# A change to a kernel

A Trainium2 kernel in Tile. Each change is traced through the code before it is run; then its result is given, and at the end why.

## The inputs

From the reference program:

~~~python
D_MODEL = 1024
BATCH = 1
SEQ = 256
DEPTH = 2
DEC_BATCH = 8
DEC_SEQ = 1
PAST_LEN = 1024
PAGE_SIZE = 128
F32 = jnp.float32
RET_HEADS = 4
RET_DK = 128
RET_DV = 128
RET_CHUNK = 128
ROPE_BASE = 10000.0
SSD_HEADS = 16
SSD_HEAD_DIM = 64
SSD_GROUPS = 2
SSD_STATE = 128
SSD_CONV = 4
SSD_CHUNK = 128
SSD_INNER = SSD_HEADS * SSD_HEAD_DIM
SSD_CONV_DIM = SSD_INNER + 2 * SSD_GROUPS * SSD_STATE
SWA_Q_HEADS = 8
SWA_KV_HEADS = 2
SWA_HEAD_DIM = 64
WINDOW = 128
SWA_QBLK = 128
N_BUCKETS = 32
BUCKET_MAX_DIST = 128
D_FF = ((8 * D_MODEL // 3 + 255) // 256) * 256
ALPHA = (2 * DEPTH) ** 0.25
BETA = (8 * DEPTH) ** -0.25
EPS = 1e-5
IN_SIZES = (RET_HEADS * RET_DK, RET_HEADS * RET_DK, RET_HEADS * RET_DV, RET_HEADS * RET_DV,
            SSD_INNER, SSD_CONV_DIM, SSD_HEADS,
            SWA_Q_HEADS * SWA_HEAD_DIM, SWA_KV_HEADS * SWA_HEAD_DIM, SWA_KV_HEADS * SWA_HEAD_DIM,
            3 * D_MODEL)
N_IN = sum(IN_SIZES)
~~~

The reference program's inputs, by name, type and shape:

~~~text
x_prompt: float32 [1, 256, 1024]
x_sample: float32 [8, 1, 1024]
state_ret: float32 [2, 8, 4, 128, 128]
state_ssm: float32 [2, 8, 16, 64, 128]
state_conv: float32 [2, 8, 3, 1536]
cache_swa_k: float32 [2, 8, 128, 2, 64]
cache_swa_v: float32 [2, 8, 128, 2, 64]
w_in: float32 [2, 1024, 8464]
conv_w: float32 [2, 4, 1536]
conv_b: float32 [2, 1536]
dt_bias: float32 [2, 16]
a_log: float32 [2, 16]
d_skip: float32 [2, 16]
ssd_norm_w: float32 [2, 1024]
sinks: float32 [2, 8]
rel_bias: float32 [32, 8]
w_br_ret: float32 [2, 512, 1024]
w_br_ssd: float32 [2, 1024, 1024]
w_br_swa: float32 [2, 512, 1024]
w_out: float32 [2, 1024, 1024]
ln1_g: float32 [2, 1024]
ln1_b: float32 [2, 1024]
ln2_g: float32 [2, 1024]
ln2_b: float32 [2, 1024]
w_ffn_gate: float32 [2, 1024, 2816]
w_ffn_up: float32 [2, 1024, 2816]
w_ffn_down: float32 [2, 2816, 1024]
~~~

## The kernel

This version passes the check below. Parts that the changes do not touch are left out, as marked.

~~~python
import math
from contextlib import ExitStack, nullcontext
import numpy as np
import concourse.bass as bass
import concourse.tile as tile
from concourse import mybir
from concourse._compat import with_exitstack
F32 = mybir.dt.float32
F32R = mybir.dt.float32r
AF = mybir.ActivationFunctionType
ALU = mybir.AluOpType
AX = mybir.AxisListType
PSUM = bass.MemoryType.PSUM
DRAM = bass.MemoryType.DRAM
D = 1024
DEPTH = 2
SEQ = 256
NS = 8
T = SEQ + NS
KB = D // 128
N_IN = 8464
D_FF = 2816
KF = D_FF // 128
ALPHA = (2 * DEPTH) ** 0.25
EPS = 1e-5
PAST = 1024
NEG = -1e30
RSCALE = 128**-0.5
CONV = 1536
QR, KR, VR, GR, ZZ, XBC, DT, QC, KC, GATE = 0, 512, 1024, 1536, 2048, 3072, 4608, 4624, 5136, 5392
def _bucket(dist):
    n, mx = 32, 128
    e = n // 2
    df = np.maximum(dist, 1).astype(np.float32)
    large = e + (np.log(df / np.float32(e)) / np.float32(math.log(mx / e)) * np.float32(n - e)).astype(np.int32)
    return np.where(dist < e, dist, np.minimum(large, n - 1))
def _constants():
    secs = {}
    p = np.arange(128)
    secs["ident"] = np.eye(128)
    secs["ones"] = np.ones((128, 128))
    half = 64
    inv = (10000.0 ** (-np.arange(half) / half)).astype(np.float32)
# ... lines 44 to 79 left out
    off, cols, at = {}, [], 0
# ... lines 81 to 87 left out
_CST, _OFF = _constants()
LOG_GAMMA = [math.log(1.0 - 2.0 ** (-5.0 - h)) for h in range(4)]
class Kern:
    def __init__(self, ctx, tc, a):
        self.ctx, self.tc, self.nc, self.a = ctx, tc, tc.nc, a
        self.last, self.after, self.credit = {}, (), 0
        E = ctx.enter_context
        self.cp = E(tc.tile_pool(name="cp", bufs=1))
        self.xp = E(tc.tile_pool(name="xp", bufs=1))
        self.wp = E(tc.tile_pool(name="wp", bufs=4))
        self.wps, self.nstrip = [self.wp], 0
        self.hp = E(tc.tile_pool(name="hp", bufs=3))
        self.hps, self.nsplit = [self.hp], 0
        self.gp = E(tc.tile_pool(name="gp", bufs=4))
        self.psg = E(tc.tile_pool(name="psg", bufs=4, space=PSUM))
        self.psm = E(tc.tile_pool(name="psm", bufs=4, space=PSUM))
        self.dp = E(tc.tile_pool(name="dp", bufs=2, space=DRAM))
    def mm(self, out, lhsT, rhs, start=True, stop=True):
        return self.nc.tensor.matmul(out, lhsT, rhs, start=start, stop=stop).ins
    def tr(self, out, in_):
        k = in_.shape[0]
        self.nc.tensor.transpose(out, in_, self.c("ident")[:k, :k])
    def c(self, name):
        at, n = _OFF[name]
        return self.cst[:, at : at + n]
    def act(self, out, in_, func=AF.Copy, bias=None, scale=1.0, accum=None):
        kw = {}
        if bias is not None:
            kw["bias"] = bias
        if accum is not None:
            kw["accum_out"] = accum
        i = self.nc.scalar.activation(out=out, in_=in_, func=func, scale=scale, **kw)
        self.last[func] = i.ins
        return i.ins
    def tt(self, out, a, b, op):
        return self.nc.vector.tensor_tensor(out=out, in0=a, in1=b, op=op).ins
    def mul(self, out, a, b):
        self.tt(out, a, b, ALU.mult)
    def add(self, out, a, b):
        self.tt(out, a, b, ALU.add)
    def sub(self, out, a, b):
        self.tt(out, a, b, ALU.subtract)
    def stt(self, out, a, s, b, op0, op1):
        return self.nc.vector.scalar_tensor_tensor(out=out, in0=a, scalar=s, in1=b, op0=op0, op1=op1).ins
    def ts(self, out, a, s1, op0, s2=None, op1=None):
        kw = {"op1": op1} if op1 is not None else {}
        self.nc.vector.tensor_scalar(out=out, in0=a, scalar1=s1, scalar2=s2, op0=op0, **kw)
    def dma(self, out, in_):
        return self.nc.gpsimd.dma_start(out, in_).ins
    def ld(self, out, in_):
        self.nc.sync.dma_start(out, in_)
    def pm(self, name):
        return self.psm.tile([128, 512], F32, tag="m", name=name)
    def pg(self, name):
        return self.psg.tile([128, 512], F32, tag="g", name=name)
    def strip(self, pieces, shape, name):
        pool = self.wps[self.nstrip % len(self.wps)]
        self.nstrip += 1
        t = pool.tile([128, 2048], F32, tag="w", bufs=4 if pool is self.wp else 2, name=name)
# ... lines 147 to 158 left out
    def wsplit(self, raw, shape):
        n = int(np.prod(shape))
        pool = self.hps[self.nsplit % len(self.hps)]
        self.nsplit += 1
        h, l = (pool.tile([128, 1024], F32R, tag=t, bufs=3 if pool is self.hp else 1, name=t) for t in ("wh", "wl"))
        spec = {2: "p (a b) -> p a b", 3: "p (a b c) -> p a b c"}[len(shape)]
        kw = dict(zip("abc", shape))
        kw.pop("abc"[len(shape) - 1])
        hv, lv = h[:, :n].rearrange(spec, **kw), l[:, :n].rearrange(spec, **kw)
        hf = h[:, :n].bitcast(F32).rearrange(spec, **kw)
        with self.tc.high_priority(200):
            self.act(hv, raw)
            self.sub(lv, raw, hf)
        if len(shape) == 3:
            hv = h[:, :n].rearrange("p (a b) -> p a b", a=shape[0])
            lv = l[:, :n].rearrange("p (a b) -> p a b", a=shape[0])
        return hv, lv
    def mm3(self, ps, wh, wl, xh, xl, first, last):
        self.mm(ps, wh, xh, first, False)
        self.mm(ps, wh, xl, False, False)
        self.mm(ps, wl, xh, False, last)
    def xsplit(self, h, l, src):
        self.act(h, src)
        self.sub(l, src, h.bitcast(F32))
    def gemm(self, w, x, ps, first=True, last=True):
        wh, wl = w
        n = len(x)
        for k in range(n):
            self.mm3(ps, wh[:, k], wl[:, k], x[k][0], x[k][1], first and k == 0, last and k == n - 1)
    def gemm_kouter(self, ws, x, pss):
        n = len(x)
        for k in range(n):
            for (wh, wl), ps in zip(ws, pss):
                self.mm3(ps, wh[:, k], wl[:, k], x[k][0], x[k][1], k == 0, k == n - 1)
    def load_x(self):
        nc, a, cp = self.nc, self.a, self.cp
        keep = _OFF["onehot"][0]
        self.cst = cp.tile([128, keep], F32, name="cst")
        nc.sync.dma_start(self.cst[:, 0:128], a["cst"][:, 0:128])
        self.xb = [self.xp.tile([128, KB, T + 2], F32R, name=f"x{c}") for c in "hl"]
        self.xw = [tuple(t[:, k] for t in self.xb) for k in range(KB)]
        self.x = [(h[:, :T], lo[:, :T]) for h, lo in self.xw]
        xt = [self.T4("xt")[:, :D] for _ in range(2)]
        xs = self.T4("xts")[:NS, :D]
        nc.sync.dma_start(xt[0], a["x_prompt"][0, 0:128])
        nc.sync.dma_start(xt[1], a["x_prompt"][0, 128:256])
        nc.sync.dma_start(xs, a["x_sample"][:, 0])
        bias = self.bias_table()
        next(bias)
        self.queue.append(bias)
        for k in range(KB):
            if k == KB - 1:
                self.pump(1)
            ps = self.pm("ps_x")
            for c in range(2):
                self.tr(ps[:, c * 128 : (c + 1) * 128], xt[c][:, k * 128 : (k + 1) * 128])
            self.tr(ps[:, SEQ:T], xs[:, k * 128 : (k + 1) * 128])
            self.xsplit(*self.x[k], ps[:, :T])
        self.eps = cp.tile([128, 2], F32, name="eps")
        self.neg = cp.tile([128, 128], F32R, name="neg")
        self.alpha = [cp.tile([128, 128], F32R, name=f"al{c}") for c in "hl"]
        h, lo = self.alpha
        self.act(h, self.c("ident"), scale=ALPHA)
        self.stt(lo, self.c("ident"), ALPHA, h.bitcast(F32), ALU.mult, ALU.subtract)
        nc.vector.memset(self.neg.bitcast(F32), -1.0 / 128)
        nc.vector.memset(self.eps[:, 0:1], EPS)
        nc.vector.memset(self.eps[:, 1:2], 4.0 * EPS)
    def load_const(self):
        nc, a = self.nc, self.a
        keep = _OFF["onehot"][0]
        nc.sync.dma_start(self.cst[:, 128:], a["cst"][:, 128:keep])
        self.par = [None] * DEPTH
    def params(self, l):
        nc, a, cp = self.nc, self.a, self.cp
        rows = self.T2("par_rows")[:100, :128]
        q = nc.sync.dma_start
        q(rows[0:48], a["conv_w"][l].rearrange("t (b c) -> (t b) c", c=128))
        q(rows[48:60], a["conv_b"][l].rearrange("(b c) -> b c", c=128))
        for n, nm in enumerate(("ln1_g", "ln1_b", "ln2_g", "ln2_b", "ssd_norm_w")):
            q(rows[60 + 8 * n : 68 + 8 * n], a[nm][l].rearrange("(b c) -> b c", c=128))
        ps = self.pm("ps_par")
        self.tr(ps[:, :100], rows)
        t = cp.tile([128, 100], F32, name=f"par{l}")
        self.act(t[:, :60], ps[:, :60], scale=0.5)
        self.act(t[:, 60:], ps[:, 60:100])
        hd = cp.tile([128, 16 + 16 + 8 + 8], F32, name=f"head{l}")
        q(hd[:, 0:16], a["dt_bias"][l].partition_broadcast(128))
        q(hd[:, 16:32], a["a_log"][l].partition_broadcast(128))
        for s in range(2):
            q(
                hd[s * 64 : s * 64 + 64, 32:40],
                a["d_skip"][l].rearrange("(h s) -> s h", s=2)[s].partition_broadcast(64),
            )
        q(hd[:, 40:48], a["sinks"][l].partition_broadcast(128))
        self.act(hd[:, 16:32], hd[:, 16:32], AF.Exp)
        self.par[l] = (t, hd)
    def bias_table(self):
        nc, a = self.nc, self.a
        keep = _OFF["onehot"][0]
        cs0 = self.T2("cs0")[:, : _CST.shape[1] - keep]
        nc.sync.dma_start(cs0, a["cst"][:, keep:])
        oh, sel = cs0[:32, 0:129], cs0[:8, 129:257]
        rb = self.S([32, 8], "rb")
        nc.sync.dma_start(rb, a["rel_bias"])
        row = self.T2("brow")[:8, :385]
        nc.gpsimd.memset(row[:, :383], NEG)
        nc.sync.dma_start(row[:, 383:385], a["sinks"].rearrange("l h -> h l"))
        yield
        ps = self.pm("ps_rb")
        self.mm(ps[:8, :129], rb, oh)
        nc.vector.tensor_copy(out=row[:, 127:256], in_=ps[:8, :129])
        self.bias_s = self.cp.tile([128, 131], F32, name="bias_s")
        ps = self.pm("ps_bs")
        self.mm(ps[:, :129], sel, row[:, 127:256])
        self.mm(ps[:, 129:131], sel, row[:, 383:385])
        self.act(self.bias_s, ps[:, :131])
        self.bias = self.dp.tile([8, 128, 383], F32, name="bias")
        self.ld(self.bias, row[:, :383].unsqueeze(1).to_broadcast([8, 128, 383]))
        yield
    def ln_start(self, l, which):
        self.lnp = self.par[l][0], 60 + 16 * which
        par, g0 = self.lnp
        gb = par[:, g0 : g0 + 16].rearrange("p (b k) -> p k b", b=2)
        h, lo = (t[:, :, T : T + 2] for t in self.xb)
        self.nc.vector.tensor_copy(out=h, in_=gb)
        self.sub(lo, gb, h.bitcast(F32))
        with self.tc.issue_after(self.last[AF.Tanh]):
            self.act(self.rs[:, 0:1], self.eps[:, 0:1], AF.Sqrt)
    def residual(self, m, ps, sums, final=False):
        z, (h, lo) = self.z, self.x[m]
        par, g0 = self.lnp
        if final and m == KB - 1:
            self.sq7 = self.gp.tile([128, T], F32, tag="t", name="sq")
            self.act(z[m], ps)
            self.act(self.sq7, z[m], AF.Square)
            self.add(self.s1, self.s1, z[m])
            self.act(z[m], z[m], AF.Copy, scale=par[:, g0 + m : g0 + m + 1])
            self.pvar = self.pm("ps_var")
            self.by_token(self.pvar, sums, self.c("ones")[:, 0:1], stop=False)
            return
        self.stt(z[m], h.bitcast(F32), ALPHA, ps, ALU.mult, ALU.add)
        self.stt(z[m], lo.bitcast(F32), ALPHA, z[m], ALU.mult, ALU.add)
        if m == 0:
            self.z0 = self.gp.tile([128, T], F32R, tag="z0", bufs=1, name="z0")
            self.act(self.z0, z[0])
            pc = self.pm("ps_c")
            self.shift(pc[:, :T], True)
            self.add(z[0], z[0], pc[:, :T])
            if final:
                self.s1 = self.gp.tile([128, T], F32, tag="s1", bufs=1, name="s1")
                self.act(self.s1, z[0])
        elif m == 1:
            if not final:
                self.s1 = self.gp.tile([128, T], F32, tag="s1", bufs=1, name="s1")
            self.add(self.s1, self.s1 if final else z[0], z[1])
        else:
            self.add(self.s1, self.s1, z[m])
        if sums is not None:
            sq = sums if m == 0 else self.gp.tile([128, T], F32, tag="t", name="sq")
            self.act(sq, z[m], AF.Square)
            if m:
                self.add(sums, sums, sq)
        else:
            if m == 0:
                self.pvar = self.pm("ps_var")
            sq = self.gp.tile([128, T], F32, tag="t", name="sq")
            self.act(sq, z[m], AF.Square)
            self.mm(self.pvar[:, :T], self.c("ones"), sq, m == 0, m == KB - 1)
        g = par[:, g0 + m : g0 + m + 1]
        if final:
            self.act(z[m], z[m], AF.Copy, scale=g)
        else:
            self.act(h, z[m], AF.Copy, scale=g)
            self.stt(lo, z[m], g, h.bitcast(F32), ALU.mult, ALU.subtract)
    def shift(self, ps, first=False):
        self.mm(ps, self.neg, self.z0, first, True)
    def ln_stats(self, sums=None):
        gp = self.gp
        if sums is not None:
            self.pvar = self.pm("ps_var")
            self.mm(self.pvar[:, :T], self.c("ones"), sums)
        ps = self.pm("ps_mu")
        self.mu_mm = self.mm(ps[:, :T], self.c("ones"), self.s1)
        nmu = self.nmu = gp.tile([128, T], F32, tag="s1", bufs=1, name="nmu")
        r = self.rstd = gp.tile([128, T], F32, tag="z0", bufs=1, name="rstd")
        v = self.pvar[:, :T]
        self.act(r, ps[:, :T], AF.Square, scale=1.0 / D)
        self.act(nmu, ps[:, :T], scale=-1.0 / D)
        self.stt(v, v, 1.0 / D, r, ALU.mult, ALU.subtract)
        self.rsqrt(r, v, 1.0, 0)
        with self.tc.issue_after(self.last[AF.Sqrt]):
            self.act(self.rs[:, 0:1], self.eps[:, 0:1], AF.Tanh)
    def ln_finish(self):
        par, g0 = self.lnp
        for k0 in range(0, KB, 2):
            zb = self.zt[:, k0 * T : (k0 + 2) * T].rearrange("p (k t) -> p k t", k=2)
            self.add(zb, zb, self.nmu.unsqueeze(1).to_broadcast([128, 2, T]))
            split = k0 in (6,)
            if split:
                self.mul(zb, zb, self.rstd.unsqueeze(1).to_broadcast([128, 2, T]))
            for k in (k0, k0 + 1):
                z, (h, lo) = self.z[k], self.x[k]
                g, b = (par[:, o + k : o + k + 1] for o in (g0, g0 + 8))
                if split:
                    self.act(h, z, AF.Identity, bias=b, scale=g)
                    i = self.act(z, z, AF.Identity, bias=b, scale=g)
                else:
                    self.stt(z, z, g, self.rstd, ALU.mult, ALU.mult)
                    i = self.act(h, z, AF.Identity, bias=b)
                    j = self.stt(lo, z, b, h.bitcast(F32), ALU.add, ALU.subtract)
            if split:
                h, lo = (t[:, k0 : k0 + 2, :T] for t in self.xb)
                j = self.tt(lo, zb, h.bitcast(F32), ALU.subtract)
        self.normed = i, j
    def unnormed(self, w, after=True):
        ps = self.pg("ps_z")
        with self.tc.issue_after(self.mu_mm) if after else nullcontext():
            self.gemm(w, self.xw, ps[:, : T + 2])
        wc = self.gp.tile([128, 2], F32, tag="wc", bufs=4, name="wc")
        v = self.gp.tile([128, T], F32, tag="t", name="v")
        self.act(wc, ps[:, T : T + 2])
        self.stt(v, self.nmu, wc[:, 0:1], ps[:, :T], ALU.mult, ALU.add)
        self.mul(v, v, self.rstd)
        self.act(v, v, AF.Identity, bias=wc[:, 1:2])
        return v
    def rsqrt(self, out, v, scale, eps):
        self.act(out, v, AF.Sqrt, bias=self.eps[:, eps : eps + 1], scale=scale)
        self.nc.vector.reciprocal(out=out, in_=out)
    def pump(self, n):
        self.credit = self.credit % 1 + n
        while self.credit >= 1 and self.queue:
            g = self.queue[0]
            try:
                with ExitStack() as es:
                    for i in self.after:
                        es.enter_context(self.tc.issue_after(i))
                    next(g)
            except StopIteration:
                self.queue.pop(0)
            self.credit -= 1
    def drain(self, g):
        while g in self.queue:
            self.pump(1)
    def layer(self, l):
        a, tc = self.a, self.tc
        self.rs = self.gp.tile([128, 8], F32, tag="rs", bufs=1, name="rs")
        self.queue = []
        with ExitStack() as es:
            self.mx = es.enter_context(tc.tile_pool(name=f"mx_{l}", bufs=1, reuse_waits="tile"))
            self.st = self.mx
            self.mixers(l)
        with ExitStack() as es:
            self.fp = es.enter_context(tc.tile_pool(name=f"fp_{l}", bufs=1, reuse_waits="tile"))
            self.st = self.fp
            self.hps, self.nsplit = [self.hp] * 3 + [self.fp] * 1, 0
            self.ffn(l)
            self.hps, self.nsplit = [self.hp], 0
    def slot(self, tag, cols, bufs, name, dt=F32):
        return self.mx.tile([128, cols], dt, tag=tag, bufs=bufs, name=name)
    def E8(self, name):
        return self.xp.tile([128, 8 * T], F32, tag="e8", bufs=2, name=name)
    def E4(self, name):
        return self.slot("e4", 4 * T, 3, name)
    def E2(self, name):
        return self.slot("e2", 2 * T, 1, name)
    def E1(self, name):
        return self.slot("e1", T, 4, name)
    def T8(self, name, dt=F32):
        return self.slot("t8", 8 * T, 3, name, dt)
    def T4(self, name):
        return self.slot("t4", 4 * T, 3, name)
    def T2(self, name):
        return self.slot("t2", 2 * T, 6, name)
    def T1(self, name):
        return self.slot("t1", T, 4, name)
    def ST(self, name):
        return self.slot("stg", 512, 2, name)
    def SI(self, name):
        return self.st.tile([128, 4 * T], F32, tag="in", bufs=2, name=name)
    def SO(self, name):
        return self.st.tile([128, 4 * T], F32, tag="out", bufs=2, name=name)
    def S(self, shape, name, tag=None):
        return self.mx.tile(shape, F32, tag=tag or name, bufs=1, name=name)
    def win(self, l, c0, n):
        return self.a["w_in"][l][:, c0 : c0 + n].rearrange("(k p) c -> p k c", p=128)
    def mixers(self, l):
# ... lines 445 to 447 left out
        def unit(raw, u):
            w = self.wsplit(ucol(raw, u), (8, 128))
            ps = self.pg("ps_u")
            self.gemm(w, self.x, ps[:, :T])
            return ps
        def units(c0, n, name, done, kouter=False, unnormed=False):
            for i in range(0, n, 2):
                raw = self.strip([(0, 128, self.win(l, c0 + i * 128, 256))], (8, 256), name)
# ... lines 456 to 459 left out
                if kouter and i == 0:
                    ws = [self.wsplit(ucol(raw, u), (8, 128)) for u in range(2)]
                    pss = [self.pg("ps_u") for _ in range(2)]
                    self.gemm_kouter(ws, self.x, [p[:, :T] for p in pss])
                    for u in range(2):
# ... lines 465 to 476 left out
        for i in range(2):
# ... lines 478 to 485 left out
            for u in range(2):
# ... lines 487 to 490 left out
                else:
                    ps = self.pg("ps_u")
                    self.gemm(w, self.x, ps[:, :T])
                self.act(qc[:, t * T : (t + 1) * T], ps[:, :T])
# ... lines 495 to 502 left out
        put = lambda u, ps: self.act(vr[:, u * T : (u + 1) * T], ps[:, :T])
        units(VR, 2, "w_v", put, False, l > 0)
        if l > 0:
            self.ln_finish()
# ... lines 507 to 513 left out
        wd = self.hp.tile([128, 1024], F32R, tag="wh", name="wd")
# ... lines 515 to 518 left out
        self.sub(wd3[:, :, 16:32], rd, wdf[:, :, 0:16])
        ps = self.pg("ps_dt")
        for k in range(KB):
            self.mm(ps[:, :T], wd3[:, k], self.x[k][0], k == 0, False)
            self.mm(ps[:, :T], wd3[:, k], self.x[k][1], False, k == KB - 1)
        dtf = self.S([32, T], "dtf")
        self.act(dtf, ps[:32, :T])
# ... lines 526 to 541 left out
        def br(s, between=None):
            self.branch(l, 0, 4, lambda s: [(0, 128, half(wr, s))], ret, lambda: self.rhl, (s,), between)
        def gate_y(m, ps):
            zt = self.E1("zt")
            self.silu2(zt, ps[:, :T])
            xm = xs[:, m * T : (m + 1) * T]
            self.mul(xm, xm, zt)
        def finish(g):
            for m in range(4 * g, 4 * g + 4, 2):
                while self.heads < 2 * m + 4:
                    self.pump(1)
                units(ZZ + m * 128, 2, "w_z", lambda u, ps: gate_y(m + u, ps))
            norm = self.ssd_norm(l, g)
            self.queue.append(norm)
            return norm
# ... lines 557 to 571 left out
        for m in range(KB):
            h, lo = mh[:, m * T : (m + 1) * T], ml[:, m * T : (m + 1) * T]
            self.act(h, mix[m], scale=0.5)
            self.stt(lo, mix[m], 0.5, h.bitcast(F32), ALU.mult, ALU.subtract)
            mx.append((h, lo))
        self.ln_start(l, 0)
        wo = a["w_out"][l].rearrange("(k p) c -> p k c", p=128)
        for s in range(4):
            raw = self.strip([(0, 128, wo[:, :, s * 256 : s * 256 + 256])], (8, 256), "w_o")
            for u in range(2):
                w = self.wsplit(ucol(raw, u), (8, 128))
                ps = self.pg("ps_o")
                m = 2 * s + u
                self.gemm(w, mx, ps[:, :T], last=m == 0)
# ... lines 586 to 591 left out
    def branch(self, l, gi, kk, load, gen, hl, parts=(0, 1), between=None):
# ... lines 593 to 597 left out
        for s in parts:
            ths = []
            for i in range(2):
                graw = self.strip([(0, 128, self.win(l, GATE + gi * 1024 + (2 * s + i) * 256, 256))], (8, 256), "w_gate")
                for u in range(2):
                    w = self.wsplit(graw[:, :, u * 128 : (u + 1) * 128], (8, 128))
                    ps = self.pg("ps_gate")
                    self.gemm(w, self.x, ps[:, :T])
                    th = self.gp.tile([128, T], F32, tag="th", bufs=5, name="th")
# ... lines 607 to 614 left out
            for u in range(0, 4, per):
# ... lines 616 to 621 left out
                for v in range(per):
                    m = s * 4 + u + v
                    ps = self.pg("ps_br")
                    wv = tuple(q[:, :, v * 128 : (v + 1) * 128] for q in w)
                    self.gemm(wv, x, ps[:, :T])
                    if first:
                        self.stt(self.mix[m], ths[u + v], 1.0, ps[:, :T], ALU.add, ALU.mult)
                    else:
                        t = self.gp.tile([128, T], F32, tag="t", name="brt")
# ... lines 631 to 633 left out
    def silu2(self, out, ps):
        th = self.gp.tile([128, T], F32, tag="t", name="th2")
        self.act(th, ps, AF.Tanh, scale=0.5)
        self.stt(out, th, 1.0, ps, ALU.add, ALU.mult)
    def rope(self, out, ps):
        sw, t = self.E1("sw"), self.E1("rt")
        self.act(sw[0:64], ps[64:128, :T])
        self.act(sw[64:128], ps[0:64, :T])
        self.mul(t, ps[:, :T], self.c("cos"))
        self.mul(sw, sw, self.c("sin"))
        self.add(out, t, sw)
# ... lines 645 to 648 left out
        ps = self.pm("ps_conv")
# ... lines 650 to 663 left out
    def conv(self, l, m, ps, out):
        par = self.par[l][0]
        acc, th = self.E1("cacc"), self.E1("cth")
        self.act(acc, ps[:, :T], AF.Identity, bias=par[:, 48 + m : 49 + m], scale=par[:, 36 + m : 37 + m])
        self.act(self.craw[:, :, m], ps[:, 253:256])
        self.act(self.craws[:, :, m], ps[:, 256:264])
        for s in range(1, 4):
            w = par[:, (3 - s) * 12 + m : (3 - s) * 12 + m + 1]
            self.stt(acc[:, s:256], ps[:, 0 : 256 - s], w, acc[:, s:256], ALU.mult, ALU.add)
        self.add(acc[:, 256:264], acc[:, 256:264], self.spre[:, m])
        self.act(th, acc, AF.Tanh)
        self.stt(out, th, 1.0, acc, ALU.add, ALU.mult)
    def ssd_decay(self, l, dtf):
# ... lines 677 to 679 left out
        ps = self.pm("ps_dt")
# ... lines 681 to 707 left out
        ps = self.pm("ps_cs")
        self.mm(ps[:, 0:32], self.c("mask")[:, :128], da[:, :32])
        self.mm(ps[:, 32:64], self.c("ones"), da[:, :32])
        cs, ncs = self.S([128, 64], "cs"), self.S([128, 32], "ncs")
        self.act(cs, ps[:, :64])
# ... lines 713 to 719 left out
        ps = self.pm("ps_cst")
# ... lines 721 to 723 left out
        scr = self.dp.tile([32, 128], F32, tag="scr_cs", name="scr_cs")
# ... lines 725 to 728 left out
        ps = self.pm("ps_pk")
# ... lines 730 to 738 left out
        dd = self.dd = self.gp.tile([128, 2, 8, NS], F32, tag="dd", bufs=1, name="dd")
# ... lines 740 to 742 left out
    def ssd(self, l):
# ... lines 744 to 747 left out
        B = lambda g: bc[:, g * T : (g + 1) * T]
        C = lambda g: bc[:, (2 + g) * T : (3 + g) * T]
        dt, dw, ncs, ce, scr = self.decay
        dd = self.dd
        ps = self.pm("ps_craw")
# ... lines 753 to 760 left out
        xd = self.xd = self.gp.tile([128, 8, NS], F32, tag="xd", bufs=1, name="xd")
        self.mul(xd, xs3[:, :, SEQ:T], dd[:, 0])
        yield
        ps = self.pm("ps_bct")
# ... lines 765 to 768 left out
        scb = self.scb = self.dp.tile([NS, 512], F32, tag="scr_bc", name="scr_bc")
# ... lines 770 to 773 left out
        ps = self.pm("ps_cbs")
        self.mm(ps[:, :16], self.c("ones"), cbp.rearrange("p g b -> p (g b)"))
        self.act(cbs.rearrange("p g b -> p (g b)"), ps[:, :16])
        bt = self.T2("btok")[:, :512]
        ps = self.pm("ps_bt")
# ... lines 779 to 790 left out
        for s in range(2):
            xw = self.T4("xw")
            for c in range(2):
# ... lines 794 to 802 left out
                yield
            ps = self.pm("ps_st")
            for m in range(4):
                for c in range(2):
# ... lines 807 to 823 left out
        def load_state(b):
            s0, bb = self.SI("s0")[:, :1024], self.T1("cb")[:, :256]
            self.ld(
                s0.rearrange("p (m n) -> p m n", m=8),
                a["state_ssm"][l, b].rearrange("(m two) p n -> (two p) m n", two=2),
            )
            self.ld(bb, scb[b, 256:512].partition_broadcast(128))
            loaded.append((s0, bb))
# ... lines 832 to 898 left out
    def ssd_norm(self, l, g):
# ... lines 900 to 904 left out
        for m in range(4 * g, 4 * g + 4):
            xm = xs[:, m * T : (m + 1) * T]
            sq = self.T1("ysq")
            self.act(sq, xm, AF.Square)
            if acc is None:
                acc = sq
            else:
                self.add(acc, acc, sq)
        ps = self.pm("ps_rms")
        self.mm(ps[:, :T], self.c("ones"), acc)
        r = self.T1("yr")
        self.rsqrt(r, ps[:, :T], 1.0 / 512, 1)
# ... lines 917 to 925 left out
    def swa(self, l):
# ... lines 927 to 932 left out
        ps = self.pm("ps_ct")
# ... lines 934 to 937 left out
        ps = self.pm("ps_cts")
# ... lines 939 to 941 left out
        self.act(kvs, ps[:NS, :256])
        for src, dst, new, o in ((256, "o_k_p", "o_k_s", 0), (128, "o_v_p", "o_v_s", 128)):
            self.dma(a[dst][l, 0].rearrange("w g d -> w (g d)"), tok[:, src : src + 128])
            self.dma(a[new][l][:, 127].rearrange("b g d -> b (g d)"), kvs[:, o : o + 128])
        yield
# ... lines 947 to 959 left out
        for t in range(4):
            pss = [self.pm("ps_sc") for _ in range(2)]
            for j, n in ((0, 128), (128, 256)):
                for half in range(2):
                    P = slice(half * 64, half * 64 + 64)
                    self.mm(pss[half][:, j : j + n], qc3[P, t, j : j + 128], kT[P, 0:n])
            o = t * 384
            for ps, lg, bias in zip(pss, lgs, biases):
                self.stt(lg[:, o : o + 128], ps[:, :128], 0.125, bias[:, t, 128:256], ALU.mult, ALU.add)
                self.stt(lg[:, o + 128 : o + 384], ps[:, 128:384], 0.125, bias[:, t], ALU.mult, ALU.add)
            yield
        for half in range(2):
# ... lines 972 to 994 left out
            P = slice(half * 64, half * 64 + 64)
# ... lines 996 to 1007 left out
            self.mm(pos[0][P], tok[:, half * 64 : half * 64 + 64], pT[0])
            self.mm(pos[1][P], tok[:, half * 64 : half * 64 + 64], pT[1], True, False)
            self.mm(pos[1][P], tok[:, 128 + half * 64 : 192 + half * 64], pT[2], False, True)
            yield
        for c in range(2):
# ... lines 1013 to 1033 left out
        for k in range(2):
            s = slice(4 * k, 4 * k + 4)
            for half in range(2):
                P = slice(half * 64, half * 64 + 64)
# ... lines 1038 to 1046 left out
        ps = self.pm("ps_ss")
        for b in range(NS):
            P = slice(b % 4 * 32, b % 4 * 32 + 32)
            self.mm(ps[P, 0:128], qz3[:, b], KT3[:, b], b < 4, b > 3)
        self.mm(ps[:, 128:129], qn, self.c("ones")[:, 0:1])
        lg = self.S([128, 129], "lgs", "lgs")
        self.stt(lg, ps[:, :129], 0.125, self.bias_s[:, :129], ALU.mult, ALU.add)
# ... lines 1054 to 1065 left out
        ps = self.pm("ps_pp")
# ... lines 1067 to 1077 left out
        ps = self.pm("ps_so")
        self.mm(ps[:, 0:128], ndt, kvs[:, 128:256], True, False)
        for b in range(NS):
            P = slice(b % 4 * 32, b % 4 * 32 + 32)
            self.mm(ps[P, 0:128], qz3[:, b], vc3[:, b], False, b > 3)
        so = qn
        self.act(so, ps[:, 0:128])
# ... lines 1085 to 1087 left out
        for half in range(2):
            P = slice(half * 64, half * 64 + 64)
            src = heads[P, half * 4 : half * 4 + 4, 0:2]
            hv, lv = (x[P, :, SEQ:T].rearrange("p t (k j) -> p t k j", k=2) for x in (ch, cl))
            self.act(hv, src)
            self.sub(lv, src, hv.bitcast(F32))
        yield
    def ret(self, l):
# ... lines 1096 to 1112 left out
        ps = self.pm("ps_vs")
# ... lines 1114 to 1117 left out
        scv = self.scv = self.dp.tile([NS, 512], F32, tag="scr_v", name="scr_v")
        self.ld(scv, vs)
        ps = self.pm("ps_rs")
# ... lines 1121 to 1130 left out
        def load_state(h):
            s0 = self.SI("rs0")[:, :1024]
            self.ld(s0.rearrange("p (b v) -> p b v", b=8), a["state_ret"][l][:, h].rearrange("b k v -> k b v"))
            loaded.append(s0)
        load_state(0)
        po = [self.pm("ps_ro0"), self.pm("ps_ro1")]
        for h in range(4):
# ... lines 1138 to 1145 left out
            self.mm(po[0][:, q], s[:, 0:128], vt[:, q])
            self.mm(po[1][:, q], s[:, 128:256], vt[:, q], True, False)
            self.mm(po[1][:, q], s[:, 256:384], vt[:, 512 + h * 128 : 640 + h * 128], False, True)
            yield
        qpad = self.T4("qpadr")[:, :1024]
# ... lines 1151 to 1154 left out
        for h in range(4):
# ... lines 1156 to 1158 left out
            for b in range(NS):
                t = h * 8 + b
                P = slice(b % 4 * 32, b % 4 * 32 + 32)
# ... lines 1162 to 1168 left out
        self.ks = self.gp.tile([128, 32], F32, tag="ks", bufs=1, name="ks")
        nc.vector.tensor_copy(out=col(self.ks), in_=qk3[:, 4:8, SEQ:T])
        os, sq = self.S([128, 32], "os"), self.S([128, 32], "osq")
        self.mul(col(sq), qs, col(self.ks))
        ps = self.pm("ps_qkv")
        self.mm(ps[:, 0:32], self.c("ones"), sq)
        self.stt(col(sq), col(ps[:, 0:32]), RSCALE, vs3, ALU.mult, ALU.mult)
        self.tr(ps[:, 96:224], so)
        quad = lambda x: x.rearrange("p (i j) -> p i j", j=4)
        self.mul(
            quad(os), ps[:, 96:228].rearrange("p (j i) -> p i j", j=4)[:, 0:32:4], quad(self.c("gamma"))
        )
        self.add(os, os, sq)
        self.mm(ps[:, 32:64], self.c("ones"), os)
        self.stt(os, ps[:, 32:64], -1.0 / 128, os, ALU.mult, ALU.add)
        self.mul(sq, os, os)
        self.mm(ps[:, 64:96], self.c("ones"), sq)
        yield
        bs, mv = self.S([128, 8, 6], "rbs"), self.S([128, 8, 2], "rmv")
# ... lines 1188 to 1199 left out
        on, nb = self.T4("on"), self.S([128, 8], "nb")
# ... lines 1201 to 1226 left out
    def caches(self, l, after):
        a = self.a
        with self.tc.issue_after(after):
            self.dma(a["o_conv_s"][l][:, 0:2], a["state_conv"][l][:, 1:3])
            for src, dst in (("cache_swa_k", "o_k_s"), ("cache_swa_v", "o_v_s")):
                self.dma(a[dst][l][:, 0:127], a[src][l][:, 1:128])
    def ssm_update(self, l):
        a, dd, xd = self.a, self.dd, self.xd
        def load(b):
            s0, bb = self.SI("s0")[:, :1024], self.fp.tile([128, 256], F32, tag="bb", bufs=2, name="bb")
            self.ld(
                s0.rearrange("p (m n) -> p m n", m=8),
                a["state_ssm"][l, b].rearrange("(m two) p n -> (two p) m n", two=2),
            )
            self.ld(bb, self.scb[b, 0:256].partition_broadcast(128))
            return s0, bb
# ... lines 1243 to 1251 left out
                self.stt(sd[:, q], bb[:, (m // 4) * 128 : (m // 4) * 128 + 128], xd[:, m, b : b + 1], sd[:, q], ALU.mult, ALU.add)
                if m == 3:
                    yield
            last = self.dma(
                a["o_ssm_s"][l, b].rearrange("(m two) p n -> (two p) m n", two=2),
                sd.rearrange("p (m n) -> p m n", m=8),
            )
            yield
        self.caches(l, last)
    def ret_update(self, l):
        a, scv = self.a, self.scv
        def load(h):
            s0 = self.SI("rs0")[:, :1024]
            vb = self.fp.tile([128, 1024], F32, tag="vb", bufs=1, name="vb")
            self.ld(s0.rearrange("p (b v) -> p b v", b=8), a["state_ret"][l][:, h].rearrange("b k v -> k b v"))
            self.ld(
                vb.rearrange("p (b v) -> p b v", b=8),
                bass.AP(tensor=scv.tensor, offset=scv.offset + h * 128, ap=[[0, 128], [512, 8], [1, 128]]),
            )
            return s0, vb
        for h in range(4):
            s0, vb = load(h)
            sn = self.SO("rsn")[:, :1024]
            self.act(sn, s0, AF.Copy, scale=math.exp(LOG_GAMMA[h]))
            for b in range(NS):
                q = slice(b * 128, (b + 1) * 128)
                self.stt(sn[:, q], vb[:, q], self.ks[:, h * 8 + b : h * 8 + b + 1], sn[:, q], ALU.mult, ALU.add)
                if b == 3:
                    yield
            self.dma(a["o_ret_s"][l][:, h].rearrange("b k v -> k b v"), sn.rearrange("p (b v) -> p b v", b=8))
            yield
    def ffn(self, l):
        a, gp = self.a, self.gp
        wg = a["w_ffn_gate"][l].rearrange("(k p) c -> p k c", p=128)
        wu = a["w_ffn_up"][l].rearrange("(k p) c -> p k c", p=128)
        hh = [self.fp.tile([128, T], F32R, name=f"fh{l}_{f}") for f in range(KF)]
        hl = [self.fp.tile([128, T], F32R, name=f"fl{l}_{f}") for f in range(KF)]
        self.queue.append(self.ssm_update(l))
        self.queue.append(self.ret_update(l))
        for s in range(0, KF, 2):
            cs = slice(s * 128, (s + 2) * 128)
            rg = self.strip([(0, 128, wg[:, :, cs])], (8, 256), "w_fg")
            ru = self.strip([(0, 128, wu[:, :, cs])], (8, 256), "w_fu")
            for u in range(2):
                f = s + u
                uc = slice(u * 128, (u + 1) * 128)
                w1, w2 = self.wsplit(rg[:, :, uc], (8, 128)), self.wsplit(ru[:, :, uc], (8, 128))
                if f < 4:
                    pg, pu = self.unnormed(w1, f > 0), self.unnormed(w2)
                    if f == 3:
                        self.ln_finish()
                        self.after = self.normed
                else:
                    pg, pu = self.pg("ps_fg"), self.pg("ps_fu")
                    self.gemm(w1, self.x, pg[:, :T])
                    self.gemm(w2, self.x, pu[:, :T])
                t = self.fp.tile([128, T], F32, tag="ft", bufs=4, name="ft")
                self.act(t, pg[:, :T], AF.Tanh, scale=0.5)
                self.stt(t, t, 1.0, pg[:, :T], ALU.add, ALU.mult)
                self.mul(t, t, pu[:, :T])
                i = self.act(hh[f], t, scale=0.5)
                j = self.stt(hl[f], t, 0.5, hh[f].bitcast(F32), ALU.mult, ALU.subtract)
                if f >= 3:
                    self.after = i, j
                if f >= 3:
                    self.pump(1)
        self.ln_start(l, 1)
        final = l == DEPTH - 1
        sums = self.fp.tile([128, T], F32, name="sums")
        zt = self.E8("z2")
        self.zt = zt
        self.z = [zt[:, m * T : (m + 1) * T] for m in range(KB)]
        wd = a["w_ffn_down"][l].rearrange("(k p) c -> p k c", p=128)
        x = list(zip(hh, hl))
        for s in range(2):
            pss = [(self.pm if s == 0 else self.pg)("ps_fd") for _ in range(4)]
            if s == 1:
                self.pump(1000)
            if s == 1 and final:
                gm, br = self.fp.tile([128, 1024], F32, tag="vb", bufs=1, name="gm"), self.SI("br")[:, :D]
                bs = self.fp.tile([128, 256], F32, name="bs")
                self.ld(gm, a["ln2_g"][l].partition_broadcast(128))
                self.act(gm, gm, scale=-1.0 / D)
                self.ld(br, a["ln2_b"][l].partition_broadcast(128))
                for j in range(4):
                    self.ld(bs[j * 32 : j * 32 + 32], a["ln2_b"][l, j * 256 : (j + 1) * 256].partition_broadcast(32))
            for k0, kk in ((0, 8), (8, 8), (16, 6)):
                for i in range(2):
                    c0 = s * 512 + i * 256
                    raw = self.strip([(0, 128, wd[:, k0 : k0 + kk, c0 : c0 + 256])], (kk, 256), "w_fd")
                    for v in range(2):
                        u = 2 * i + v
                        w = self.wsplit(raw[:, :, v * 128 : (v + 1) * 128], (kk, 128))
                        m = 4 * s + u
                        self.gemm(w, x[k0 : k0 + kk], pss[u][:, :T], k0 == 0, k0 == 16 and m == 0)
                        if final and m == KB - 1 and k0 == 0:
                            self.mm3(pss[u][:, :T], *self.alpha, *self.x[m], False, False)
                        self.pump(1)
                        if k0 == 16:
                            if m:
                                self.shift(pss[u][:, :T])
                            self.residual(m, pss[u][:, :T], sums, final)
                            if final:
                                self.turn(m)
        assert not self.queue
        self.after = ()
        if final:
            self.output(sums, gm, br, bs)
        else:
            self.ln_stats(sums)
    def turn(self, m):
        if m in (0, 6):
            self.pt = [(self.pm if m == 0 else self.pg)("ps_y") for _ in range(2)]
            self.pts = self.pts + [self.pt] if m else [self.pt]
        if m == 0:
            self.pys, self.head = self.pm("ps_ys"), [None, None]
        if m in (4, 5):
            return
        for k in (4, 5, 6) if m == 6 else (m,):
            z = self.z[k]
            for c in range(2):
                t = slice(c * 128, c * 128 + 128)
                q = slice(k % 4 * 128, k % 4 * 128 + 128)
                with self.tc.issue_after(self.head[c]) if k % 4 else nullcontext():
                    i = self.nc.tensor.matmul(
                        self.pt[c][:, q], z[:, t], self.c("ident"), is_transpose=True, start=k % 4 == 0, stop=k == 7 and c == 1
                    )
                    self.head[c] = i.ins
            P, q = slice(k // 2 * 32, k // 2 * 32 + 32), slice(k % 2 * 128, k % 2 * 128 + 128)
            self.mm(self.pys[P, q], z[:, T - 32 : T], self.c("ident"), k % 2 == 0, False)
    def by_token(self, out, src, w, start=True, stop=True):
        for c in range(2):
            with self.tc.issue_after(i) if c else nullcontext():
                i = self.mm(out[:, c : c + 1], src[:, c * 128 : (c + 1) * 128], w, start and c == 0, False)
        with self.tc.issue_after(i):
            for j in range(4):
                self.mm(out[j * 32 : j * 32 + 32, 2:3], src[:, T - 32 : T], w, False, stop)
    def output(self, sums, gm, br, bs):
        a, nc = self.a, self.nc
        one = self.c("ones")[:, 0:1]
        ps = self.pg("ps_st")
        self.by_token(ps, self.s1, one)
        self.by_token(self.pvar, self.sq7, one, start=False)
        mean = lambda out, t, w: self.mm(out, self.s1[:, t : t + out.shape[0]], w, False, True)
        f = [slice(s * 512, (s + 1) * 512) for s in range(2)]
        for c, s in ((0, 0), (1, 0), (0, 1)):
            mean(self.pts[s][c], c * 128, gm[:, f[s]])
            if c:
                for j in range(4):
                    mean(self.pys[j * 32 : j * 32 + 32, 0:256], T - 32, gm[:, j * 256 : (j + 1) * 256])
        st = self.fp.tile([128, 3, 3], F32, name="stat")
        m2, r, q = (st[:, i] for i in range(3))
        self.act(m2, ps[:, 0:3], AF.Square, scale=1.0 / D)
        self.stt(r, self.pvar[:, 0:3], 1.0 / D, m2, ALU.mult, ALU.subtract)
        self.rsqrt(r, r, 1.0, 0)
        self.mul(q, ps[:, 0:3], r)
        y = [self.SO("yt0")[:, :D], self.SO("yt1")[:, :D]]
        t = y[1][:, f[1]]
        self.act(t, gm[:, f[1]], AF.Copy, scale=q[:, 1:2])
        nc.gpsimd.tensor_tensor(out=t, in0=t, in1=br[:, f[1]], op=ALU.add)
        ys = self.SI("yts")[:, :256]
        for c, s in ((0, 0), (1, 0), (1, 1), (0, 1)):
            o = y[c][:, f[s]]
            self.stt(o, self.pts[s][c], r[:, c : c + 1], t if c and s else br[:, f[s]], ALU.mult, ALU.add)
            nc.sync.dma_start(a["o_y_p"][0, c * 128 : (c + 1) * 128, f[s]], o)
            if c and not s:
                self.stt(ys, self.pys[:, 0:256], r[:, 2:3], bs, ALU.mult, ALU.add)
                for j in range(4):
                    q = nc.scalar.dma_start
                    q(a["o_y_s"][:, 0, j * 256 : (j + 1) * 256], ys[j * 32 + 24 : j * 32 + 32])
@with_exitstack
def hybrid_trunk(ctx: ExitStack, tc: tile.TileContext, a):
    k = Kern(ctx, tc, a)
    for l in range(DEPTH):
        k.layer(l)
_INS = [
    "x_prompt", "x_sample", "state_ret", "state_ssm", "state_conv", "cache_swa_k", "cache_swa_v",
    "w_in", "conv_w", "conv_b", "dt_bias", "a_log", "d_skip", "ssd_norm_w", "sinks", "rel_bias",
    "w_br_ret", "w_br_ssd", "w_br_swa", "w_out", "ln1_g", "ln1_b", "ln2_g", "ln2_b",
    "w_ffn_gate", "w_ffn_up", "w_ffn_down",
]
_OUTS = [
    ("o_y_p", (1, 256, 1024)), ("o_y_s", (8, 1, 1024)),
    ("o_ret_p", (2, 1, 4, 128, 128)), ("o_ssm_p", (2, 1, 16, 64, 128)), ("o_conv_p", (2, 1, 3, 1536)),
    ("o_k_p", (2, 1, 128, 2, 64)), ("o_v_p", (2, 1, 128, 2, 64)),
    ("o_ret_s", (2, 8, 4, 128, 128)), ("o_ssm_s", (2, 8, 16, 64, 128)), ("o_conv_s", (2, 8, 3, 1536)),
    ("o_k_s", (2, 8, 128, 2, 64)), ("o_v_s", (2, 8, 128, 2, 64)),
]
def kernel(**inputs):
    import numpy as _np
    import concourse.bacc as _bacc
    import concourse.tile as _tile
    from concourse import mybir as _mybir
    from concourse.bass_utils import run_bass_kernel_spmd as _run
    nc = _bacc.Bacc("TRN2", target_bir_lowering=False, num_devices=1)
    arrays, args = {}, {}
    given = {name: inputs[name] for name in _INS}
    given["cst"] = _CST
    for name, v in given.items():
        v = _np.ascontiguousarray(v)
        arrays[f"in_{name}_dram"] = v
        args[name] = nc.dram_tensor(f"in_{name}_dram", v.shape, _mybir.dt.from_np(v.dtype), kind="ExternalInput").ap()
    for i, (name, shape) in enumerate(_OUTS):
        args[name] = nc.dram_tensor(f"out_{i}_dram", shape, _mybir.dt.float32, kind="ExternalOutput").ap()
    with _tile.TileContext(nc, schedule_with_timeline_sim=True) as tc:
        hybrid_trunk(tc, args)
    r = _run(nc, [arrays], core_ids=[0])
    return tuple(r.results[0][f"out_{i}_dram"] for i in range(len(_OUTS)))
~~~

## The check

Each version is built for the chip and then run in the instruction-level simulator with its race detector on. The run must end, and the outputs must be finite and agree with the reference within bounds. A version can fail by a data race, a semaphore race, a deadlock, NaN or inf, wrong values, a read of memory that it has not written, or a refusal by the build. The simulator fills memory that was never written with NaN and refuses most reads of bytes that still belong to an earlier tile. Tile gives a tile its slot at its first write; tiles of one tag take their slots in the order in which the code first writes them, while other ready work may be reordered; a deadlock over slots is found when the kernel is built. The race detector takes semaphore waits and drains, with what follows from them, as order. Queue order serves between TensorE's matmuls and transposes, except in the row-tile case below; on another engine it does not order a compute instruction's write after an earlier compute instruction's read, whatever the distance. It also counts as data races, when nothing orders them, two engines on one PSUM bank and 32-partition quadrant, reads included; two matmuls from different row tiles of one tiling mode into one bank and quadrant; and two Pool instructions in which different Q7 cores both read or both write the same 16 partitions, the cores being counted from each operand's start partition. A wait on an engine's compute instruction covers its earlier compute instructions. Most reads of SBUF or PSUM bytes last written under another tensor's name are refused, padding included.

## Change 1, to the kernel above

~~~diff
--- before.py
+++ after.py
@@ -288,13 +288,17 @@
         z, (h, lo) = self.z, self.x[m]
         par, g0 = self.lnp
         if final and m == KB - 1:
-            self.sq7 = self.gp.tile([128, T], F32, tag="t", name="sq")
+            self.pstat = self.pg("ps_sum"), self.pm("ps_var")
+            for p, src in zip(self.pstat, (self.s1, sums)):
+                self.by_token(p, src, stop=False)
+            sq, s1 = (self.gp.tile([128, T], F32, tag="t", name="sq") for _ in range(2))
             self.act(z[m], ps)
-            self.act(self.sq7, z[m], AF.Square)
-            self.add(self.s1, self.s1, z[m])
+            self.act(sq, z[m], AF.Square)
+            for p, src in zip(self.pstat, (z[m], sq)):
+                self.by_token(p, src, start=False)
+            self.add(s1, self.s1, z[m])
+            self.s1 = s1
             self.act(z[m], z[m], AF.Copy, scale=par[:, g0 + m : g0 + m + 1])
-            self.pvar = self.pm("ps_var")
-            self.by_token(self.pvar, sums, self.c("ones")[:, 0:1], stop=False)
             return
         self.stt(z[m], h.bitcast(F32), ALPHA, ps, ALU.mult, ALU.add)
         self.stt(z[m], lo.bitcast(F32), ALPHA, z[m], ALU.mult, ALU.add)
@@ -1379,7 +1383,8 @@
                     self.head[c] = i.ins
             P, q = slice(k // 2 * 32, k // 2 * 32 + 32), slice(k % 2 * 128, k % 2 * 128 + 128)
             self.mm(self.pys[P, q], z[:, T - 32 : T], self.c("ident"), k % 2 == 0, False)
-    def by_token(self, out, src, w, start=True, stop=True):
+    def by_token(self, out, src, start=True, stop=True):
+        w = self.c("ones")[:, 0:1]
         for c in range(2):
             with self.tc.issue_after(i) if c else nullcontext():
                 i = self.mm(out[:, c : c + 1], src[:, c * 128 : (c + 1) * 128], w, start and c == 0, False)
@@ -1388,10 +1393,7 @@
                 self.mm(out[j * 32 : j * 32 + 32, 2:3], src[:, T - 32 : T], w, False, stop)
     def output(self, sums, gm, br, bs):
         a, nc = self.a, self.nc
-        one = self.c("ones")[:, 0:1]
-        ps = self.pg("ps_st")
-        self.by_token(ps, self.s1, one)
-        self.by_token(self.pvar, self.sq7, one, start=False)
+        ps, pq = self.pstat
         mean = lambda out, t, w: self.mm(out, self.s1[:, t : t + out.shape[0]], w, False, True)
         f = [slice(s * 512, (s + 1) * 512) for s in range(2)]
         for c, s in ((0, 0), (1, 0), (0, 1)):
@@ -1402,7 +1404,7 @@
         st = self.fp.tile([128, 3, 3], F32, name="stat")
         m2, r, q = (st[:, i] for i in range(3))
         self.act(m2, ps[:, 0:3], AF.Square, scale=1.0 / D)
-        self.stt(r, self.pvar[:, 0:3], 1.0 / D, m2, ALU.mult, ALU.subtract)
+        self.stt(r, pq[:, 0:3], 1.0 / D, m2, ALU.mult, ALU.subtract)
         self.rsqrt(r, r, 1.0, 0)
         self.mul(q, ps[:, 0:3], r)
         y = [self.SO("yt0")[:, :D], self.SO("yt1")[:, :D]]
~~~

### Trace

1. The diff, in order.
   - `residual`, final branch at m = 7: `self.sq7` is dropped. `self.pstat` takes one tile of tag "g" (`ps_sum`) and one of tag "m" (`ps_var`). `by_token` runs on the old `self.s1` and on `sums`. Two tiles of tag "t" follow (`sq`, `s1`). `by_token` runs again on `z[m]` and `sq`. The sum goes into the new `s1`, and `self.s1` is rebound.
   - `by_token`: the `w` argument becomes a local.
   - `output`: `ps_st` and both `by_token` calls go. `ps, pq = self.pstat`.
   - `output`: the variance reads `pq` in place of `self.pvar`.

2. Names and arity. The new signature is `by_token(self, out, src, start=True, stop=True)`. The printed callers are now only the two loops in `residual`, with keywords `stop=False` and `start=False`. `w = self.c("ones")[:, 0:1]` is the same view that both old callers passed. `self.pvar` is still set by `ln_stats` and the non-final branch, and `output` no longer touches it. The loop variable `p` does not shadow `ps`, the argument holding the down-projection result.

3. Slots of tag "g", bufs 4. Is there a slot for `ps_sum` while `pss` is alive? At s = 1, `pss` is four tiles of tag "g", m = 4, 5, 6, 7, each first written at k0 = 0. At k0 = 16 the order is residual(4), residual(5), residual(6), turn(6), gemm for m = 7, residual(7). `turn(6)` takes two `ps_y` tiles, which fit the slots of m = 4 and m = 5 after their `stt` reads. `ps_sum` is the third request. The slot of m = 6 is free after `self.stt(z[m], h.bitcast(F32), ALPHA, ps, ...)` in residual(6), and that read needs nothing from m = 7. The first write to `ps_sum` therefore does not need the `ps_fd` tile of m = 7 released, although that tile is read only later, by `self.act(z[m], ps)`. Live at the peak: ps_fd(7), two `ps_y`, `ps_sum`, which is 4 of 4. Nothing later asks for a "g" tile, because `ps_st` is gone.

4. Slots of tag "m", bufs 4. Half s = 0 took four for m = 0 to 3. `ps_c`, two `ps_y` and `ps_ys` follow. `ps_var` comes at m = 7, as the removed line did. Live then: two `ps_y`, `ps_ys`, `ps_var`, again 4. All of m = 0 to 3 have been read by their residuals, and `ps_c` was read by the `add` on `z[0]`. `pump(1000)` at the start of s = 1 emptied the queue, so no generator asks for another. No cycle appears here.

5. Tag "t" in `gp`, bufs 4. `sq` and `s1` are first written in the order `self.act(sq, ...)`, `self.add(s1, ...)`, the order of their creation. Earlier `sq` tiles of m = 1 to 6 are each finished by `self.add(sums, sums, sq)`. At m = 7 two slots are wanted; both depend only on earlier adds. `s1` stays live into `output`, which allocates nothing of tag "t". The pool does not grow.

6. Accumulation bits in `ps_sum`. First call, source the old `s1`, start = True. The c = 0 matmul writes column 0 over 128 partitions with `start and c == 0` true. Per the Trainium skill's PSUM page, it clears the bits of the 2 KiB bank over all four quadrants and writes. The c = 1 matmul writes column 1 with start False, finds clear bits and overwrites. The four j matmuls write column 2 in partitions 0-31, 32-63, 64-95 and 96-127, also overwriting. Second call, source `z[7]`, start False throughout: column 0 adds to column 0, column 1 to column 1, column 2 to column 2 in each quadrant. No matmul of the second call clears anything. The same arithmetic holds for `ps_var` with `sums` then `sq`.

7. Could the clearing matmul be scheduled after another write of its bank? c = 1 stands under `issue_after(i)` of c = 0, and the j matmuls under that of c = 1. Each matmul of the second call overlaps its counterpart's bytes from the first, so Tile's write tracking keeps it later, and every one of those is behind the first c = 0. The two banks interleave in code, but their groups are in separate banks, so neither clear reaches the other.

8. Row tiles and races among the matmuls. Every `src` slice spans 128 partitions, so K = 128 and only the column tile differs: starts 0, 32, 64, 96. There are no two different row tiles in one bank; TensorE queue order suffices, and its matmuls complete in program order according to the Trainium skill's TensorE page.

9. Which values are summed? Before m = 7, `self.s1` is an ACT copy of z0 plus z1 to z6, and `sums` holds the squares of z0 to z6. At m = 7 the code runs `self.act(z[m], ps)`, then the square, then `by_token` on `z[m]` and `sq`. The scaled copy `self.act(z[m], z[m], AF.Copy, scale=par...)` comes last. Thus ps_sum = sum(z0..z6) + z7 unscaled, and ps_var = the eight squares. A double count would arise if the add were in place before the first `by_token`; it comes after, and into a different tile.

10. Overwrite of `z[7]`. Its unscaled bytes are read by TensorE (six matmuls as lhsT), by ScalarE's square and by VectorE's add, and then overwritten by ScalarE. All these go through one tile with tracked accesses, so Tile makes the write wait for the TensorE and VectorE readers. `turn(7)` reads the scaled form afterwards, as needed for the output.

11. Operands. `z[7]` slices are F32 SBUF of 128 or 32 columns, with F32 `ones`; `self.mm(self.pys[P, q], z[:, T - 32 : T], ...)` already uses such an lhsT. T - 32 = 232, and 232 to 264 is inside the tile. The new matmul outputs are PSUM F32 of one column. The new `s1` is written over its whole [128, T].

12. `output`. `mean` takes `self.s1`, now the new tile, the sum of all eight, for `out.shape[0]` of 128 or 32. `self.act(m2, ps[:, 0:3], ...)` reads columns 0 to 2, all written in all four quadrants. `stt(r, pq[:, 0:3], 1/D, m2, ...)` has one PSUM tensor input. `self.mul(q, ps[:, 0:3], r)` reads the ps bank on VectorE after ScalarE read it; Tile's bank tracking orders the pair. The final j matmuls carry stop True, and the c ones stop False, a flag with no effect on hardware by the same PSUM page.

13. Precision: the split only changes where z7 joins the fp32 sum, in PSUM instead of in SBUF. The variance stays E[z²] − mean², and a difference of fp32 rounding is far below a bound on normalised outputs. The left-out lines of `mixers` and others do not decide any of this.

14. Weighing. No fault stands from the slots, the bits, the order or the values. The riskiest new access is the `by_token` read of unscaled `z[7]` that the in-place scaling follows; it closes with the code order before `self.act(z[m], z[m], AF.Copy, scale=...)` and Tile's tracking. The second risk is the fourth "g" slot for `ps_sum`, closed by the m = 6 read in `residual`. The forecast is a pass.

Verdict before the run: it passes the check (chance of passing: 91 in 100).

### Result

The version passed the check.

## Why change 1 passed

A near version deadlocked:

~~~text
DeadlockException: Deadlock detected!
Tile ps_var_13854 (needed by I-13861, InstMatmult from kernel.py::106) is waiting for a slot of tag 'm' of pool 'psm' (bufs=4); all of that tag's slots are held by ps_sum_13853, ps_y_13369, ps_y_13370, ps_ys_13371.
If the tiles on a line above must be live at the same time, raise bufs= for their tag or give some of them another tag.
  line 1458, in kernel: with _tile.TileContext(nc, schedule_with_timeline_sim=True) as tc:
~~~

From that version to this one:

~~~diff
--- before.py
+++ after.py
@@ -289,5 +289,5 @@
         par, g0 = self.lnp
         if final and m == KB - 1:
-            self.pstat = self.pm("ps_sum"), self.pm("ps_var")
+            self.pstat = self.pg("ps_sum"), self.pm("ps_var")
             for p, src in zip(self.pstat, (self.s1, sums)):
                 self.by_token(p, src, stop=False)
~~~

The place most likely to break is the fourth slot of tag "m" at m = 7. Three of its four slots are already held for good: `turn(0)` took two `ps_y` and `ps_ys`, and `output` reads all three at its end. Only one slot is left.

The line that keeps this right is `self.pstat = self.pg("ps_sum"), self.pm("ps_var")`. `ps_var` takes the last "m" slot. `ps_sum` takes a "g" slot, where the m = 7 `ps_fd` tile and the second pair of `ps_y` make three, so it is the fourth of four.

The near version wrote `self.pm("ps_sum")`. Its message names exactly those holders: `ps_sum_13853`, `ps_y_13369`, `ps_y_13370`, `ps_ys_13371`, with `ps_var_13854` waiting. `ps_sum` cannot be released first: its last reader, `self.mul(q, ps[:, 0:3], r)`, needs `r`, which is computed from `pq`, the waiting tile. The `ps_y` and `ps_ys` reads need `r` too.

The rule is that `bufs=4` tiles of one tag can be live at once; it comes from the code and the message. The build stopped, so no program of the near version reached a chip.

The trace in hindsight. Steps 3 and 4 decided it. Recounted, they hold: "g" has `ps_fd` of m = 7, two `ps_y` and `ps_sum`, 4 of 4; "m" has two `ps_y`, `ps_ys` and `ps_var`, 4 of 4. The six `by_token` matmuls per source in step 10 are 2 plus 4, and T - 32 = 232 in step 11 is right. Step 14 ranked the in-place scaling of `z[7]` above the slots, while the near run shows the slots to be the tight place. The pass settles the slot, ordering and initialisation doubts for the checker. Step 13's claim about rounding was an estimate; the pass shows only that the outputs stay within the bounds. No step rested on left-out lines.

To carry over. When a change makes one more PSUM tile live late in a kernel, count the live tiles of its tag at that first write, including those whose last read is in the closing function, and, if they hold all of the tag's slots, check that some holder's release does not need the waiting tile.
